# A change to a kernel

A Trainium2 kernel in raw Bass. Each change is traced through the code before it is run; then its result is given, and at the end why.

## The inputs

From the reference program:

~~~python
D_MODEL = 1024
BATCH = 1
SEQ = 512
DEPTH = 2
N_EVEN = (DEPTH + 1) // 2
N_ODD = DEPTH // 2
ALPHA = (2 * DEPTH) ** 0.25
BETA = (8 * DEPTH) ** -0.25
LN_EPS = 1e-5
SC_WIDTH = D_MODEL
SC_KERNEL = 3
SSM_INNER = D_MODEL
SSM_HEADDIM = 64
SSM_HEADS = SSM_INNER // SSM_HEADDIM
SSM_GROUPS = 2
SSM_STATE = 128
SSM_CONV = 4
SSM_CHUNK = 128
SSM_XBC = SSM_INNER + 2 * SSM_GROUPS * SSM_STATE
MIX0_IN = 3 * SC_WIDTH + SSM_INNER + SSM_XBC + SSM_HEADS
MIX0_OUT = SC_WIDTH + SSM_INNER
FOX_HEADS = 16
FOX_HEADDIM = D_MODEL // FOX_HEADS
FOX_WIDTH = FOX_HEADS * FOX_HEADDIM
FOX_IN = 3 * FOX_WIDTH + FOX_HEADS
FOX_BLOCK = 128
D_FF = 2816
FFN_KERNEL = 3
DEPTH_2 = 1
HEAD_DIM = 64
DIFF_HEADS = 8
DIFF_VDIM = 2 * HEAD_DIM
NSA_HEADS = 16
NSA_GROUPS = 4
NSA_HPG = NSA_HEADS // NSA_GROUPS
CMP_BLOCK = 32
CMP_STRIDE = 16
CMP_HIDDEN = 256
SEL_BLOCK = 64
SEL_TOP = 16
WINDOW = 512
FORCED_SCORE = 1e4
D_FF_2 = 4 * D_MODEL
ROPE_THETA = 10000.0
EPS = 1e-6
Q_BLOCK = 128
def setup_inputs(seed=0):
    out = dict(first_inputs(seed))
    for name, value in second_inputs(seed + 1).items():
        if name != "x":
            out[name + "_2"] = value
    return out
def setup_inputs(seed=0):
    import zlib
    import numpy as np
    out = dict(_drawn_inputs(seed))
    spreads = {}
    factors = {'ssm_conv_b': 5.913,
     'ssm_d': 2.97,
     'ssm_norm_g': 8.0,
     'ffn_conv_b': 8.0,
     'ln_mix_g_2': 3.545,
     'diff_q_norm_g_2': 6.493,
     'diff_k_norm_g_2': 6.451,
     'diff_lambda_q1_2': 7.604,
     'diff_lambda_k1_2': 6.443,
     'diff_lambda_q2_2': 3.028,
     'diff_subln_g_2': 7.355,
     'nsa_q_norm_g_2': 8.0,
     'nsa_k_norm_g_2': 8.0,
     'cmp_pos_k_2': 8.0,
     'cmp_pos_v_2': 3.751,
     'ln_mlp_g_2': 3.297}
    for name, (base, spread) in spreads.items():
        noise = np.random.default_rng([zlib.crc32(name.encode()), seed]).standard_normal(out[name].shape)
        drawn = base * np.exp(spread * noise) if base else spread * noise
        out[name] = __import__('jax').numpy.asarray(drawn.astype(out[name].dtype))
    for name, factor in factors.items():
        out[name] = (out[name] * factor).astype(out[name].dtype)
    return out
~~~

## The kernel

This version passes the check below. Parts that the changes do not touch are left out, as marked.

~~~python
import math
from collections import namedtuple
from contextlib import ExitStack
import numpy as np
import concourse.bass as bass
from concourse import mybir
F32, F32R, BF16 = mybir.dt.float32, mybir.dt.float32r, mybir.dt.bfloat16
ALU = mybir.AluOpType
ACT = mybir.ActivationFunctionType
AX = mybir.AxisListType.X
P = 128
SEQ, DM = 512, 1024
NC_ = SEQ // P
KT = DM // P
# ... lines 15 to 17 left out
HEADS, HD = 16, 64
SCALE = HD ** -0.5
# ... lines 20 to 24 left out
CMP_BLOCK, CMP_STRIDE, CMP_HIDDEN = 32, 16, 256
NCMP = (SEQ - CMP_BLOCK) // CMP_STRIDE + 1
NSA_G = 4
# ... lines 28 to 31 left out
def build(nc, A, out):
# ... lines 33 to 35 left out
    def place(name, shape, dt=F32, at=None):
        size = int(np.prod(shape[1:])) * (2 if dt == BF16 else 4)
        if at is None:
            at = cursor[0]
            cursor[0] += (size + 31) // 32 * 32
        return nc.alloc_sbuf_tensor_at(name, shape, dt, offset=at)
# ... lines 42 to 54 left out
    IDF = place("IDF", [P, P])
    ONES = place("ONES", [P, P])
    IDB = place("IDB", [P, P], BF16)
    MROW = place("MROW", [P, P], BF16)
    MCOL = place("MCOL", [P, P], BF16)
# ... lines 60 to 62 left out
    BCP = place("BCP", [P, 768])
    narrow1 = cursor[0]
    SW = [(place("SWH1", [P, KT, 32], F32R), place("SWL1", [P, KT, 32], F32R)),
          (place("SWH2", [P, KT, 48], F32R), place("SWL2", [P, KT, 48], F32R))]
    TINY = place("TINY", [P, 512])
# ... lines 68 to 73 left out
    CPOS = place("CPOS", [P, 2, 16], at=narrow1 + 1024)
# ... lines 75 to 83 left out
    RAW = place("RAW", [P, 2, 1024])
# ... lines 85 to 91 left out
    def a_(name, kb, shape, dt=F32):
        size = int(np.prod(shape[1:])) * (2 if dt == BF16 else 4)
        assert arena + kb * 1024 + size <= nc.sbuf_usable_end, (name, (nc.sbuf_usable_end - arena) / 1024)
        return place(name, shape, dt, at=arena + int(kb * 1024))
    PS = ctx.enter_context(nc.psum_tensor("PS", [P, 8, 512], F32))
# ... lines 97 to 100 left out
    B_DTB, B_ALOG, B_D, B_BF = 0, 16, 32, 48
# ... lines 102 to 104 left out
    hi_ready, lo_ready, unit_done = sem("hi_ready"), sem("lo_ready"), sem("unit_done")
# ... lines 106 to 110 left out
    def lo(dve, b, U, i, u):
# ... lines 112 to 114 left out
    def mm3(pe, o, wh, wl, ah, al, first, last, rhs_is_weight=False):
# ... lines 116 to 171 left out
    def unit_tm(pe, b, U, i, u, banks, k0, before=None, tile_ready=None):
# ... lines 173 to 194 left out
    def kmajor_src(w, tile0=0):
        def src(i, u):
            return rows(w)[:, tile0:, :][:, ds(2 * i, 2), u * 512:(u + 1) * 512]
        return src
    def tm_src(w, col0):
        def src(i, u):
# ... lines 201 to 236 left out
    first, total = {}, 0
    for name, U, bodies, _ in STREAM:
        first[name] = total
# ... lines 240 to 310 left out
    def param_dma(sp):
        for g, r, src, n in PARAM_ROWS:
            sp.dma_start(PROW[r:r + n, g, :], src).then_inc(su.par, 16)
        sp.dma_start(SWR[:, :, 0:16], rows(w0)[:, :, 5632:5648]).then_inc(su.small, 16)
        sp.dma_start(SWR[:, :, 16:32], rows(wf)[:, :, 3072:3088]).then_inc(su.small, 16)
        sp.dma_start(SWR[:, :, 32:80], rows(w2)[:, :, 5632:5680]).then_inc(su.small, 16)
    def broadcast_dma(sp):
        for c, src, n in BCAST:
            sp.dma_start(BCP[:, c:c + n], src[0, :].partition_broadcast(P)).then_inc(su.bc, 16)
# ... lines 320 to 372 left out
    def setup_dve(dve):
        def low(f):
            dve.wait_ge(su.hi, f + 1)
            dve.tensor_tensor(XL[:, f, :], PS[:, 2 + f % 6, :], XH[:, f, :], ALU.subtract).then_inc(su.xl, 1)
        low(0)
        for u in range(2):
            dve.wait_ge(hi_ready, u + 1)
            dve.tensor_tensor(WL[:, u, :], RAW[:, u, :], WH[:, u, :], ALU.subtract).then_inc(lo_ready, 1)
# ... lines 381 to 395 left out
        for to, by in ((C_HG, C_LFG + 8), (C_HB, C_LFB + 8)):
# ... lines 397 to 402 left out
    def narrow_split_dve(dve):
        dve.wait_ge(su.sw, 2)
        dve.tensor_tensor(SW[0][1][:, :, :], SWR[:, :, 0:32], SW[0][0][:, :, :], ALU.subtract).then_inc(su.sw, 1)
        dve.tensor_tensor(SW[1][1][:, :, :], SWR[:, :, 32:80], SW[1][0][:, :, :], ALU.subtract).then_inc(su.sw, 1)
    YH = a_("YH", 0, [P, 16, SEQ], F32R)
    YL = a_("YL", 32, [P, 16, SEQ], F32R)
# ... lines 409 to 413 left out
    ACST = a_("ACST", 116.25, [HEADS, SEQ])
    norm_s = shared("norm", "sq ssq ev var std dg bc tmp hi xl stat root rst z turned y")
    STAT = a_("STAT", 120, [P, 96])
    BN = STAT[:, 0:48].rearrange("p (c u k) -> p c u k", c=NC_, u=2)
    MEAN = STAT[:, 48:56].rearrange("p (c k) -> p c k", c=NC_)
    TOKEN_ROW = a_("TOKEN_ROW", 78, [P, SEQ])
    SDEV, RSTD, SHIFT = STAT[:, 56:60], STAT[:, 60:64], STAT[:, 64:68]
    SQSUM, ROOT, BY_ROOT, BY_TOKEN = STAT[:, 68:72], STAT[:, 72:76], STAT[:, 76:80], STAT[:, 80:84]
    SPARE = STAT[:, 84:88]
    TT = a_("TT", 88, [P, 4, SEQ])
    GBA, GBB = a_("GBA", 109, [P, 2, DM]), a_("GBB", 100, [P, 2, DM])
# ... lines 425 to 427 left out
    def norm_turn():
        return turn(norm_s, stat=NC_, root=NC_, rst=NC_, z=NC_ + 1, turned=KT, tmp=KT, hi=KT, xl=KT)
    def factor_turn():
        return turn(norm_s, y=NC_, root=1, rst=1, dg=1, bc=1, ev=1, tmp=2 * KT)
# ... lines 432 to 436 left out
    def turn_tile(pe, s, src, f, chunks, free=None):
# ... lines 438 to 508 left out
    def high_parts_act(act, s, amid=None):
        for f in range(KT):
            if f == 5 and amid is not None:
                amid(act)
            act.wait_ge(s.tmp, s.at.tmp + f + 1)
            act.activation(XH[:, f, :], TT[:, f % 4, :], ACT.Copy).then_inc(s.hi, 1)
    def tiles_dve(dve, s, g, b, amid=None):
        for f in range(KT + 1):
            if f == 6 and amid is not None:
                amid(dve)
            if f < KT:
# ... lines 520 to 522 left out
                dve.tensor_scalar(TT[:, f % 4, :], PS[:, 4 + f % 4, :], PCOL[:, g + f:g + f + 1], PCOL[:, b + f:b + f + 1],
                                  ALU.mult, ALU.add).then_inc(s.tmp, 1)
            if f:
                k = f - 1
                dve.wait_ge(s.hi, s.at.hi + k + 1)
                dve.tensor_tensor(XL[:, k, :], TT[:, k % 4, :], XH[:, k, :], ALU.subtract).then_inc(s.xl, 1)
# ... lines 529 to 655 left out
    def ffn_up_dve(dve, l, s, rows_loaded):
# ... lines 657 to 660 left out
        def body(i, row=None, chunk=None):
            for u in range(4):
# ... lines 663 to 677 left out
                dve.scalar_tensor_tensor(out=UT[:, u, :], in0=UP[:, u, 2:2 + SEQ], scalar=tap[2],
                                         in1=UT[:, u, :], op0=ALU.mult, op1=ALU.add).then_inc(s.conv, 1)
                if u % 2:
                    dve.wait_ge(s.silu, s.at.silu + j + 3)
# ... lines 682 to 707 left out
    CY = a_("CY", 114.25, [P, SEQ])
    ZS = a_("ZS", 80, [P, 2, SEQ])
    GL = a_("GL", 88, [P, 7, SEQ])
    t64 = [TINY[:, 64 * k:64 * (k + 1)] for k in range(8)]
    def heads4(ap):
        return ap.rearrange("p (c h) -> p c h", c=NC_)
# ... lines 714 to 744 left out
    sd = sems("sd", "tr ev dt e w ln dta t1 scan t2 tot acs exps cb cbt bt xdec st h")
    V_, E_, W_, R_, Q_, LN_, DTA, DTV = t64
# ... lines 747 to 750 left out
    def xbc_pe(pe):
        for n in range(12):
# ... lines 753 to 766 left out
            if n == 6:
                pe.wait_ge(sd.dta, 1)
                for c in range(NC_):
                    last = pe.transpose(PS[0:16, 6, c * P:(c + 1) * P], DTA[:, c * 16:(c + 1) * 16], IDF[:, :])
                last.then_inc(sd.t1, 1)
                pe.matmul(PS[:, 7, 0:64], ONES[:, :], DTA, start=True, stop=True).then_inc(sd.tot, 1)
            if n == 8:
                pe.wait_ge(sd.scan, 1)
                for c in range(NC_):
                    last = pe.transpose(PS[:, 5, c * 16:(c + 1) * 16], ACST[0:16, c * P:(c + 1) * P], IDF[0:16, 0:16])
                last.then_inc(sd.t2, 1)
    def xbc_act(act):
        early_hi(act, first["xbc"], ex)
        for n in range(13):
            if n < 12:
                if n < 2:
                    rest_hi(act, first["xbc"], n)
                else:
                    hi(act, first["xbc"], 4, n // 4, n % 4)
# ... lines 786 to 791 stand in the diff
            if n == 4:
                act.wait_ge(sd.e, 1)
                act.activation(E_, V_, ACT.Abs)
                act.drain()
# ... lines 796 to 804 stand in the diff
    def xbc_dve(dve):
        dve.memset(XP[:, :, 0:3], 0.0)
        dve.drain().then_inc(xb.conv, 4)
        early_lo(dve, first["xbc"], ex)
        for n in range(12):
            if n < 2:
                rest_lo(dve, first["xbc"], n)
            else:
# ... lines 813 to 818 stand in the diff
            q = XQ[:, n % 4, :]
            tap = [PCOL[:, C_SSM + 12 * t + n:C_SSM + 12 * t + n + 1] for t in range(4)]
            dve.tensor_scalar(q, XP[:, n % 4, 0:SEQ], tap[0], PCOL[:, C_SSMB + n:C_SSMB + n + 1], ALU.mult, ALU.add)
            dve.drain()
            for t in (1, 2, 3):
                last = dve.scalar_tensor_tensor(out=q, in0=XP[:, n % 4, t:t + SEQ], scalar=tap[t], in1=q,
                                                op0=ALU.mult, op1=ALU.add)
# ... lines 826 to 828 left out
            if n == 2:
                narrow_dve(dve, nr[0], 4, 16, ACST)
                dve.wait_ge(su.bc, 16 * len(BCAST))
                for r in range(2):
                    dve.tensor_copy(DCOL[64 * r:64 * r + 64, :], BCP[64 * r:64 * r + 64, B_D + r:B_D + 16:2])
            if n == 3:
                dve.wait_ge(sd.dt, 1)
                dve.tensor_tensor(heads4(V_), heads4(PS[:, 5, 0:64]),
                                  BCP[:, B_DTB:B_DTB + 16].unsqueeze(1).to_broadcast([P, NC_, 16]), ALU.add)
                dve.drain().then_inc(sd.e, 1)
            if n == 4:
                dve.wait_ge(sd.w, 1)
# ... lines 841 to 855 stand in the diff
                                           0.0, ALU.mult, ALU.add)
                dve.drain().then_inc(sd.scan, 1)
# ... lines 858 to 869 left out
    N_GATE, N_Z, N_OUT = 24, 8, 8
    TURNS = {0: (0, 1, 2), 1: (3, 4), 2: (5, 6, 7), 3: (8, 9)}
    ga = sems("ga", "copied ch y hi lo")
    zg = sems("zg", "silu u")
    gn = [turn(norm_s, ev=1, sq=4, ssq=2, var=1, std=1, dg=1, bc=1, tmp=4, hi=4, xl=4) for _ in range(GROUPS)]
    def mixer_unit_pe(pe, n):
        if n < N_GATE:
# ... lines 877 to 879 left out
            else:
                pe.wait_ge((ga.copied, ga.ch, ga.y)[k], j)
            unit_fm(pe, first["gate"], 6, n // 6, n % 6, PS[:, k, :], XH, XL)
        elif n < N_GATE + N_Z:
            j = n - N_GATE
            if j < 2:
                pe.wait_ge((ga.copied, ga.ch)[j], KT)
            else:
                pe.wait_ge(zg.silu, j - 1)
            unit_fm(pe, first["z"], 2, j // 2, j % 2, PS[:, j % 2, :], XH, XL)
        else:
            half, i = divmod(n - N_GATE - N_Z, 4)
# ... lines 892 to 898 stand in the diff
            pe.wait_ge(lo_ready, first["out0a"] + 4 * half + i + 1)
            for k in range(2):
# ... lines 901 to 906 stand in the diff
    def mixer_pe(pe):
        for n in range(N_GATE + N_Z + N_OUT):
# ... lines 909 to 911 left out
            for t in TURNS.get(n, ()):
# ... lines 913 to 915 left out
                for c in range(NC_):
                    last = pe.transpose(PS[:, 3 + t % 4, c * P:(c + 1) * P], xbc_dst(t)[:, c * P:(c + 1) * P], IDF[:, :])
# ... lines 918 to 939 left out
            if 8 <= n < 24 and n % 2 == 0:
# ... lines 941 to 947 left out
                for hh in range(2):
                    half = slice(HD * hh, HD * hh + HD)
# ... lines 950 to 958 stand in the diff
                k = (n - 9) // 2
                pe.wait_ge(sh.m, k + 1)
# ... lines 961 to 987 left out
            if z in (6, 10):
                s = gn[z // 10]
                pe.wait_ge(s.dg, s.at.dg + 1)
                if z == 10:
                    pe.wait_ge(gn[0].tmp, gn[0].at.tmp + 4)
                pe.matmul(PS[:, 7, :], ONES[:, :], GL[:, 6, :], start=True, stop=True).then_inc(s.bc, 1)
    def mixer_stream(fn, e, n):
        if n < N_GATE:
            fn(e, first["gate"], 6, n // 6, n % 6)
        elif n < N_GATE + N_Z:
            fn(e, first["z"], 2, (n - N_GATE) // 2, n % 2)
        else:
            fn(e, first["out0a"], 4, (n - N_GATE - N_Z) // 4, n % 4)
# ... lines 1001 to 1010 stand in the diff
                    act.activation(BT[:, :, (t - 8) * P:(t - 7) * P], PS[:, 3 + t % 4, :].rearrange("p (c t) -> p c t", c=NC_),
                                   ACT.Copy).then_inc(sd.bt, 1)
# ... lines 1013 to 1016 left out
            if 9 <= n < 25 and n % 2 == 1:
# ... lines 1018 to 1021 left out
                for hh in range(2):
                    for c in range(NC_):
                        col = c * 16 + 2 * k + hh
                        last = act.activation(EM[:, hh, c * P:(c + 1) * P], PS[:, 3 + hh, c * P:(c + 1) * P], ACT.Exp,
# ... lines 1026 to 1031 stand in the diff
                act.wait_ge(zg.u, j + 1)
                if j >= 4:
                    act.wait_ge(gn[0].ssq, gn[0].at.ssq + (j - 4) // 2 + 1)
# ... lines 1035 to 1043 left out
            if z in (7, 11):
                s, g = gn[z // 11], z // 11
                for f in range(4):
                    act.wait_ge(s.tmp, s.at.tmp + f + 1)
# ... lines 1048 to 1059 stand in the diff
                act.activation(ZS[:, z % 2, :], PS[:, z % 2, :], ACT.Silu).then_inc(zg.silu, 1)
    def per_head(ap):
        return ap.unsqueeze(2).to_broadcast([P, HEADS, HD])
    def by_head(ap):
        return ap.rearrange("p (h d) -> p h d", h=HEADS)
    def head_columns_dve(dve):
        for r in range(4):
            q = slice(32 * r, 32 * r + 32)
            c = 32 * r + r // 2
            dve.tensor_copy(HSEL[q, :, r // 2], IDF[q, c:c + 16:2]).then_inc(sh.sel, 1)
    def pair_columns_dve(dve, k):
        if k >= 2:
            dve.wait_ge(sh.bc, k - 1)
        dve.tensor_copy(PSEL[:, k % 2, :].rearrange("p (a d) -> p a d", a=2),
                        HSEL[:, k, :].unsqueeze(2).to_broadcast([P, 2, HD])).then_inc(sh.sel, 1)
# ... lines 1075 to 1081 left out
    def state_dve(dve, c):
# ... lines 1083 to 1089 left out
        if c:
            dve.tensor_tensor(HS[:, c, :], HS[:, c, :], new, ALU.add)
        else:
            dve.tensor_copy(HS[:, c, :], new)
        dve.drain().then_inc(sd.h, 1)
    def mixer_dve(dve):
        dve.memset(CHP[:, 0:2], 0.0)
# ... lines 1097 to 1106 stand in the diff
                    dve.tensor_tensor(XDT[:, :, t * P:(t + 1) * P].rearrange("p c (h d) -> p c h d", h=2),
                                      PS[:, 3 + t % 4, :].rearrange("p (c h d) -> p c h d", c=NC_, h=2),
                                      heads4(DTV)[:, :, 2 * t:2 * t + 2].unsqueeze(3).to_broadcast([P, NC_, 2, HD]),
# ... lines 1110 to 1117 left out
            if 9 <= n < 25 and n % 2 == 1:
                k = (n - 9) // 2
                dve.wait_ge(sh.e, k + 1)
# ... lines 1121 to 1126 stand in the diff
                dve.wait_ge(sd.tr, 10 + k + 1)
                dve.tensor_tensor(YT[:, P:SEQ], PS[:, 6, P:SEQ], EAS[:, P:SEQ], ALU.mult)
                dve.scalar_tensor_tensor(out=y, in0=y, scalar=DCOL[:, k:k + 1], in1=PS[:, 5, :], op0=ALU.mult,
                                         op1=ALU.add)
                dve.drain().then_inc(sh.y, 1)
                dve.tensor_tensor(XSF[:, k, P:SEQ], XSF[:, k, P:SEQ], YT[:, P:SEQ], ALU.add)
                dve.drain()
            if z in (6, 10):
# ... lines 1135 to 1138 left out
                dve.tensor_tensor(GL[:, 6, :].rearrange("p (c t) -> p c t", c=NC_),
                                  IDF[:, :].unsqueeze(1).to_broadcast([P, NC_, P]),
                                  GL[:, 5, 4:4 + NC_].unsqueeze(2).to_broadcast([P, NC_, P]), ALU.mult).then_inc(s.dg, 1)
            if z in (7, 11):
                s, g = gn[z // 11], z // 11
                dve.wait_ge(s.bc, s.at.bc + 1)
                for f in range(4):
                    q = 4 * g + f
                    dve.tensor_tensor(XSF[:, q, :], XSF[:, q, :], PS[:, 7, :], ALU.mult).then_inc(s.tmp, 1)
                dve.drain()
                for f in range(4):
                    q = 4 * g + f
                    dve.wait_ge(s.hi, s.at.hi + f + 1)
                    dve.scalar_tensor_tensor(out=YL[:, 8 + q, :], in0=XSF[:, q, :], scalar=PCOL[:, C_NG + q:C_NG + q + 1],
                                             in1=YH[:, 8 + q, :], op0=ALU.mult, op1=ALU.subtract).then_inc(s.xl, 1)
            mixer_stream(lo, dve, n)
            if 6 <= n < 22 and n % 2 == 0:
                pair_columns_dve(dve, (n - 6) // 2)
            if n < N_GATE and n % 3 == 1:
                j = n // 3
                dve.wait_ge(ga.copied, j + 1)
# ... lines 1160 to 1165 stand in the diff
                for t in (1, 2):
# ... lines 1167 to 1174 stand in the diff
                dve.tensor_tensor(CY[:, :], CT[:, :], PS[:, 2, :], ALU.mult).then_inc(ga.y, 1)
            if 0 <= z < KT:
                dve.wait_ge(zg.silu, z + 1)
                dve.tensor_tensor(XSF[:, z, :], XSF[:, z, :], ZS[:, z % 2, :], ALU.mult).then_inc(zg.u, 1)
# ... lines 1179 to 1190 left out
    def tm_copies(act, name, s, dst, q):
        act.wait_ge(unit_done, first[name] + 4 * q + 4)
        for c in range(NC_):
            act.activation(dst[:, c, 512 * q:512 * q + 512], PS[:, 4 * (q % 2) + c, :], ACT.Copy).then_inc(s.left, 1)
    def tm_act(act, name, s, dst, beside=None):
# ... lines 1196 to 1202 left out
    def foxqk_pe(pe):
        name, s = "foxqk", fq
        def body(i):
            if at_start(i, 0):
                unit_pair(pe, first[name], (PS[:, 0, :], PS[:, 1, :]), tiles_pe(pe, n1, X))
            else:
                for u in range(2):
                    pe.wait_ge(s.left, s.at.left + 2 * i + u + 1)
                    unit_fm(pe, first[name], 2, i, u, PS[:, u, :], XH, XL)
                    if isinstance(i, int) and u == 0:
                        narrow_turn_pe(pe, nr[1], 4, 16, NCUM).then_inc(fg.f, 1)
# ... lines 1214 to 1227 left out
        chunk, at = PTAT[b]
# ... lines 1229 to 1238 left out
        for hh in range(2):
# ... lines 1240 to 1266 left out
        for hh, b, at in CHUNKS[chunk]:
# ... lines 1268 to 1304 left out
    def pair_exps_act(act, s, t, sub, Px, chunks=5):
# ... lines 1306 to 1403 left out
    fg = sems("fg", "f w ln sp t1")
    fa = pair_turn(KT)
    def foxqk_act(act):
        def step(i, u):
            ring_step(hi, act, "foxqk", i, u)
            act.wait_ge(unit_done, first["foxqk"] + 2 * i + u + 1)
        for i in range(4):
            for u in range(2):
                step(i, u)
                act.activation(QT[:, 2 * i + u, :], PS[:, u, :], ACT.Copy, scale=SCALE).then_inc(fq.left, 1)
                if (i, u) == (1, 1):
                    act.wait_ge(fg.w, 1)
                    act.activation(E_, V_, ACT.Abs)
                    act.drain()
                    act.activation(E_, E_, ACT.Exp, scale=-1.0).then_inc(fg.ln, 1)
                elif (i, u) == (2, 1):
                    act.wait_ge(fg.w, 2)
                    act.activation(LN_, W_, ACT.Ln).then_inc(fg.ln, 1)
# ... lines 1422 to 1428 left out
    def foxqk_stage_dve(dve):
        def body(i):
            for u in range(2):
# ... lines 1432 to 1441 left out
                elif n == 2:
                    dve.wait_ge(fg.f, 1)
                    dve.tensor_tensor(heads4(V_), heads4(PS[:, 5, 0:64]),
                                      BCP[:, B_BF:B_BF + 16].unsqueeze(1).to_broadcast([P, NC_, 16]), ALU.add)
                    dve.drain()
                    dve.tensor_scalar(V_, V_, -1.0, None, ALU.mult)
                    dve.drain().then_inc(fg.w, 1)
                elif n == 4:
                    dve.wait_ge(fg.ln, 1)
                    softplus_dve_b(dve, V_, E_, W_, R_, Q_)
                    dve.drain().then_inc(fg.w, 1)
                elif n == 6:
                    dve.wait_ge(fg.ln, 2)
# ... lines 1455 to 1467 stand in the diff
                pair_scores_pe(pe, fa, 0, sub, *fox_operands)
        elif n == 7:
            pair_scores_pe(pe, fa, 0, 2, *fox_operands)
    def fox_begin_act(act, n):
        if n == 5:
            for sub in range(2):
                pair_exps_act(act, fa, 0, sub, PB)
        elif n == 6:
# ... lines 1476 to 1482 stand in the diff
        dve.tensor_tensor_scan(NCUM[:, :], ONE16[:, :], PS[0:16, 5, :], 0.0, ALU.mult, ALU.add)
        dve.drain()
        for r in (0, HD):
            dve.tensor_copy(NC2[r:r + 16, :], NCUM[:, :])
        dve.drain()
        for r in (0, HD):
            dve.tensor_tensor(NC2[r + 32:r + 48, :], NCUM[:, :], NC2[0:16, :], ALU.subtract)
        for r in range(4):
            q = slice(32 * r, 32 * r + 32)
# ... lines 1492 to 1500 stand in the diff
                    pair_weights_dve(dve, fa, 0, sub)
            elif n == 6:
                pair_maxima_dve(dve, fa, 0, 2)
                pair_weights_dve(dve, fa, 0, 2)
# ... lines 1505 to 1535 left out
    def rope_chunk(dve, t, out_, nh, RAB, c, ss, TMP):
        h = HD // 2
        tmp = TMP[:, 0:nh * HD].rearrange("p (h d) -> p h d", h=nh)
        dve.tensor_tensor(t, t, ss.unsqueeze(2).to_broadcast([P, nh, HD]), ALU.mult)
        dve.drain()
        for a, b in ((0, h), (h, 0)):
            dve.tensor_tensor(tmp[:, :, a:a + h], t[:, :, b:b + h],
                              RAB[:, c, 1, a:a + h].unsqueeze(1).to_broadcast([P, nh, h]), ALU.mult)
        dve.drain()
        dve.tensor_tensor(t, t, RAB[:, c, 0, :].unsqueeze(1).to_broadcast([P, nh, HD]), ALU.mult)
        dve.drain()
        if len(out_.shape) == 4:
            t, tmp = (a.unsqueeze(2).to_broadcast([P, nh, 2, HD]) for a in (t, tmp))
        dve.tensor_tensor(out_, t, tmp, ALU.add)
        dve.drain()
    def head_ss_chunk(dve, t, ss, TMP):
        _, nh, w = t.shape
        tmp = TMP[:, 0:nh * w].rearrange("p (h d) -> p h d", h=nh)
        dve.tensor_tensor(tmp, t, t, ALU.mult)
        dve.drain()
        dve.tensor_reduce(ss, tmp, AX, ALU.add)
        dve.drain()
# ... lines 1558 to 1561 left out
    def per(ap, n):
        return ap.rearrange("p (h d) -> p h d", h=n)
    TQ = a_("TQ", 0, [P, NC_, DM])
    TK = a_("TK", 16, [P, NC_, DM])
    DV = a_("DV", 32, [P, NC_, DM])
    DQF = a_("DQF", 48, [P, KT, SEQ])
    DKF = a_("DKF", 64, [P, KT, SEQ])
# ... lines 1569 to 1584 left out
    def dturn_pe(pe, tiles, bank):
        for k in tiles:
            src, f = (TQ, k) if k < KT else (TK, k - KT)
# ... lines 1588 to 1590 left out
    def dturned_act(act, tiles, bank):
        for k in tiles:
            dst, f, scale = (DQF, k, SCALE) if k < KT else (DKF, k - KT, 1.0)
            act.wait_ge(rd.tr, rd.at.tr + k + 1)
            act.activation(dst[:, f, :], PS[:, bank + f % 4, :], ACT.Copy, scale=scale).then_inc(rd.ev, 1)
# ... lines 1596 to 1621 left out
    def dproj_act(act):
        load_table(act, TABD)
        for n in range(24):
# ... lines 1625 to 1630 left out
            elif u == 3:
                dst = (TQ, TK, DV)[body // 2]
# ... lines 1633 to 1661 left out
    def dss_dve(dve, halves):
        for h in halves:
            t, ss, _ = dhalf(h)
# ... lines 1665 to 1669 left out
    def drope_dve(dve, h):
        t, ss, c = dhalf(h)
# ... lines 1672 to 1725 left out
        for b, at in DCHUNKS[chunk]:
# ... lines 1727 to 1832 left out
    KN = [a_("KSN", 56, [P, NC_, NSA_G * HD]), a_("KWN", 60, [P, NC_, NSA_G * HD])]
    KS2 = a_("KS2", 8, [P, NC_, NSA_G, 2, HD])
    KW2 = [a_("KW2A", 32, [P, 2, NSA_G, 2, HD]), a_("KW2B", 56, [P, 2, NSA_G, 2, HD])]
# ... lines 1836 to 1838 left out
    TABN, RABN, TMPN = a_("TABN", 72, [P, NC_, 2, HD]), a_("RABN", 74, [P, NC_, 2, HD]), a_("TMPN", 76, [P, DM])
    CW = [a_("CWK", 40, [P, 16, CMP_HIDDEN]), a_("CWV", 56, [P, 16, CMP_HIDDEN])]
    GFM = a_("GFM", 80, [P, SEQ])
    KC2 = a_("KC2", 80, [P, NSA_G, SEQ])
    CKT = a_("CKT", 80, [P, 4, 2, HD])
    RABKN = [a_("RABKS", 82, [P, NC_, 2, HD]), a_("RABKW", 84, [P, NC_, 2, HD])]
    CMASK = a_("CMASK", 86, [P, NC_, 32])
    RH = a_("RH", 24, [P, 16, P])
# ... lines 1847 to 1854 left out
    def keys_twice(b, c):
        return KW2[c // 2][:, c % 2, :, :, :] if b else KS2[:, c, :, :, :]
    lf = turn(left_s, left=20)
    sl, rq, rk = turn(rope_s, ss=1, rt=1), turn(rope_s, tab=1, ss=2, rt=2, rope=8, tr=8, ev=8), \
# ... lines 1859 to 1920 left out
    def cscores_pe(pe, groups):
        for g in groups:
            for k in range(2 * NC_):
                qb, j = divmod(k, 2)
                for r in range(2):
                    half = slice(r * HD, (r + 1) * HD)
# ... lines 1927 to 2048 left out
    def cmp_shift_act(act, n, groups):
        for g in groups:
            half, bank = slice((g % 2) * HD, (g % 2 + 1) * HD), 2 * n + g // 2
# ... lines 2052 to 2065 left out
    def mix2_act(act):
        mix2_dma(act)
        for n in range(STEPS2):
# ... lines 2069 to 2076 left out
            if n == 6:
                act.wait_ge(r0.bc, r0.at.bc + 1)
                act.activation(TOKEN_ROW[:, :], PS[:, 3, :], ACT.Copy).then_inc(r0.ev, 1)
# ... lines 2080 to 2086 left out
            elif n == 4:
                act.wait_ge(sl.ss, sl.at.ss + 1)
                act.activation(TINY[:, 224:256], TINY[:, 192:224], ACT.Sqrt, bias=EPS[:, 1:2], scale=1.0 / P).then_inc(sl.rt, 1)
# ... lines 2090 to 2114 left out
            elif n == 18:
                act.wait_ge(cm.ss, 1)
# ... lines 2117 to 2124 left out
            elif n == 21:
                act.wait_ge(cm.kt, 1)
                act.activation(KCF[:, :, :], PS[:, 0, 0:P].rearrange("p (g n) -> p g n", g=NSA_G), ACT.Copy).then_inc(cm.kcf, 1)
# ... lines 2128 to 2151 left out
    def subln_dve(dve, step):
        def head(c):
            return per(OD[:, c, :], 8)
        if step < NC_:
            head_ss_chunk(dve, head(step), TINY[:, 192 + 8 * step:200 + 8 * step], TMPN)
            if step == NC_ - 1:
                dve.drain().then_inc(sl.ss, 1)
# ... lines 2159 to 2168 left out
    def query_half(h):
        body, c = divmod(h, NC_)
        return per(TQ[:, c, 512 * body:512 * body + 512], 8), TINY[:, 64 * body + 8 * c:64 * body + 8 * c + 8], c
    def query_ss_dve(dve, halves):
        for h in halves:
            t, ss, _ = query_half(h)
            head_ss_chunk(dve, t, ss, TMPN)
    def query_rope_dve(dve, h):
        t, ss, c = query_half(h)
        rope_chunk(dve, t, t, 8, RABN, c, ss, TMPN)
        dve.drain().then_inc(rq.rope, 1)
    def rope_inverse_dve(dve, s, k, c0, n):
        dve.wait_ge(s.rt, s.at.rt + k + 1)
# ... lines 2182 to 2205 stand in the diff
        dve.tensor_copy(CKT[:, 0, 0, :], PS[:, 1, 0:HD])
        dve.drain()
        dve.tensor_tensor(CKT[:, 0, 1, :], CKT[:, 0, 0, :], CKT[:, 0, 0, :], ALU.mult)
        dve.drain()
        dve.tensor_reduce(LAM[:, 6:7], CKT[:, 0, 1, :], AX, ALU.add).then_inc(cm.ss, 1)
# ... lines 2211 to 2250 left out
    def cweights_dve(dve):
        total, inv, scale = (TINY[:, 256 + k * NCH:256 + (k + 1) * NCH] for k in (1, 2, 3))
        dve.wait_ge(ca.ex, NSA_G)
# ... lines 2254 to 2269 left out
    def mix2_dve(dve):
        for n in range(STEPS2):
            if GA < n < GB and n % 2:
                jj = (n - GA) // 2
                dve.wait_ge(unit_done, b2 + n + 1)
                dve.tensor_tensor(GD[:, jj, :], PS[:, 5 + 2 * (jj % 2), :], TOKEN_ROW[:, :], ALU.mult).then_inc(r0.tmp, 1)
            elif n >= GC:
                dve.wait_ge(unit_done, b2 + n + 1)
                dve.tensor_tensor(SGN[:, n - GC, :], PS[:, gate2_bank(n - GC), :], TOKEN_ROW[:, :], ALU.mult).then_inc(r0.tmp, 1)
            lo(dve, b2, 0, 0, n)
            if n == 4:
                dve.tensor_tensor(TOKEN_ROW[:, :].rearrange("p (c t) -> p c t", c=NC_),
                                  IDF[:, :].unsqueeze(1).to_broadcast([P, NC_, P]),
                                  BY_ROOT.unsqueeze(2).to_broadcast([P, NC_, P]), ALU.mult).then_inc(r0.dg, 1)
            if n == STEPS2 - 2:
                for sub in range(2):
                    pair_maxima_dve(dve, na, 0, sub)
            jj = (n - GA) // 2 - 1
# ... lines 2288 to 2294 stand in the diff
                subln_dve(dve, n)
            if n == 1:
                narrow_dve(dve, nr[2], 4, 48, GFM)
            elif 8 <= n <= 11:
                for f in ((0, 1, 2), (3, 4, 5), (6, 7), ())[n - 8]:
                    dve.wait_ge(sp2.hi, f + 1)
                    dve.scalar_tensor_tensor(out=YDL[:, f, :], in0=PS[:, 4 + f % 4, :], scalar=PCOL[:, C_SUB:C_SUB + 1],
                                             in1=YDH[:, f, :], op0=ALU.mult, op1=ALU.subtract).then_inc(sp2.lo, 1)
# ... lines 2303 to 2305 left out
                if n == 11:
                    dve.drain().then_inc(rq.ss, 1)
# ... lines 2308 to 2318 left out
            elif n == 18:
                cmp_key_ss_dve(dve)
                query_ss_dve(dve, (6, 7))
                dve.drain().then_inc(rq.ss, 1)
# ... lines 2323 to 2338 left out
            elif n == 34:
                cweights_dve(dve)
# ... lines 2341 to 2359 stand in the diff
        pool.wait_ge(sp2.tr, KT)
        pool.memset(RH[:, :, :], 0.0)
# ... lines 2362 to 2366 left out
        rope_tables_pool(pool, RABKN[0], TABN, B_GAIN["ks"], rk.tab)
        rope_tables_pool(pool, RABKN[1], TABN, B_GAIN["kw"], rk.tab)
# ... lines 2369 to 2407 left out
    mg = sems("mg", "free y hi lo")
# ... lines 2409 to 2425 left out
    def merge_dve(dve):
        early_lo(dve, first["merge"], em)
        for jj in range(KT):
# ... lines 2429 to 2432 left out
            dve.wait_ge(unit_done, first["merge"] + jj + 1)
            dve.tensor_tensor(MT[:, jj % 2, :], SGN[:, jj, :], PS[:, jj, :], ALU.mult).then_inc(mg.free, 1)
            dve.drain()
            dve.tensor_tensor(MT[:, jj % 2, :], MT[:, jj % 2, :], GD[:, jj, :], ALU.add).then_inc(mg.y, 1)
            dve.wait_ge(mg.hi, jj + 1)
            dve.tensor_tensor(MXL[:, jj, :], MT[:, jj % 2, :], MXH[:, jj, :], ALU.subtract).then_inc(mg.lo, 1)
# ... lines 2439 to 2442 left out
    def mlp_up(name, s, bank, after=None, free=None, added=None, beside=None):
# ... lines 2444 to 2454 left out
        def f_act(act):
            act.drain().then_inc(s.relu, 2)
            def body(i):
                for u in range(2):
                    ring_step(hi, act, name, i, u)
                    act.wait_ge(unit_done, first[name] + 2 * i + u + 1)
# ... lines 2461 to 2637 left out
    def _(sp):
        x_part(sp, 0, 0, su.xa)
        for name, U, bodies, src in STREAM:
            b = first[name]
            def body(i, tail=False):
                for u in range(U):
# ... lines 2644 to 2656 left out
                    dst = RAW[:, slot, :].rearrange("p (k c) -> p k c", k=s.shape[1])
# ... lines 2658 to 2695 left out
def constants():
    half = HD // 2
# ... lines 2698 to 2719 left out
~~~

## The check

Each version is built for the chip and then run in the instruction-level simulator with its race detector on. The run must end, and the outputs must be finite and agree with the reference within bounds. A version can fail by a data race, a semaphore race, a deadlock, NaN or inf, wrong values, a read of memory that it has not written, or a refusal by the build. The simulator fills memory that was never written with NaN and refuses most reads of bytes that still belong to an earlier tile.

## Change 1, to the kernel above

~~~diff
--- before.py
+++ after.py
@@ -786,6 +786,9 @@
                 act.wait_ge(unit_done, first["xbc"] + n + 1)
                 act.wait_ge(xb.conv, n + 1 if n < 4 else n - 3 + 4)
                 act.activation(XP[:, n % 4, 3:3 + SEQ], PS[:, n % 4, :], ACT.Copy).then_inc(xb.copied, 1)
+            if n == 5:
+                act.wait_ge(sd.ln, 1)
+                act.activation(LN_, W_, ACT.Ln).then_inc(sd.ln, 1)
             if n >= 1:
                 act.wait_ge(xb.conv, 4 + n)
                 act.activation(xbc_dst(n - 1), XQ[:, (n - 1) % 4, :], ACT.Silu).then_inc(xb.free, 1)
@@ -796,9 +799,6 @@
                 act.activation(E_, E_, ACT.Exp, scale=-1.0)
                 act.activation(BCP[:, 752:768], BCP[:, B_ALOG:B_ALOG + 16], ACT.Exp)
                 act.drain().then_inc(sd.w, 1)
-            if n == 5:
-                act.wait_ge(sd.ln, 1)
-                act.activation(LN_, W_, ACT.Ln).then_inc(sd.ln, 1)
             if n == 10:
                 act.wait_ge(sd.acs, 1)
                 act.activation(DEC[:, 0:2, :], DEC[:, 0:2, :], ACT.Exp).then_inc(sd.exps, 1)
@@ -813,6 +813,14 @@
                 lo(dve, first["xbc"], 4, n // 4, n % 4)
             if n == 0:
                 params_dve(dve)
+            if n == 5:
+                dve.wait_ge(sd.ln, 2)
+                dve.tensor_tensor(DTV, R_, LN_, ALU.add)
+                dve.drain()
+                dve.scalar_tensor_tensor(out=heads4(DTA), in0=heads4(DTV), scalar=-1.0,
+                                         in1=BCP[:, B_ALOG:B_ALOG + 16].unsqueeze(1).to_broadcast([P, NC_, 16]),
+                                         op0=ALU.mult, op1=ALU.mult)
+                dve.drain().then_inc(sd.dta, 1)
             dve.wait_ge(xb.copied, n + 1)
             if n >= 4:
                 dve.wait_ge(xb.free, n - 3)
@@ -841,15 +849,7 @@
                 dve.tensor_copy(BCP[:, B_ALOG:B_ALOG + 16], BCP[:, 752:768])
                 softplus_dve_b(dve, V_, E_, W_, R_, Q_)
                 dve.drain().then_inc(sd.ln, 1)
-            if n == 5:
-                dve.wait_ge(sd.ln, 2)
-                dve.tensor_tensor(DTV, R_, LN_, ALU.add)
-                dve.drain()
-                dve.scalar_tensor_tensor(out=heads4(DTA), in0=heads4(DTV), scalar=-1.0,
-                                         in1=BCP[:, B_ALOG:B_ALOG + 16].unsqueeze(1).to_broadcast([P, NC_, 16]),
-                                         op0=ALU.mult, op1=ALU.mult)
-                dve.drain().then_inc(sd.dta, 1)
-            if n == 7:
+            if n == 6:
                 dve.wait_ge(sd.t1, 1)
                 for c in range(NC_):
                     dve.tensor_tensor_scan(ACST[0:16, c * P:(c + 1) * P], ONES[0:16, :], PS[0:16, 6, c * P:(c + 1) * P],
@@ -892,7 +892,7 @@
             if i == 0 and half == 0:
                 pe.wait_ge(ga.hi, KT)
                 pe.wait_ge(ga.lo, KT)
-                pe.wait_ge(zg.silu, KT)
+                pe.wait_ge(zg.silu, KT - 1)
             if i == 0 and half == 1:
                 pe.wait_ge(gn[1].tmp, gn[1].at.tmp + 4)
             slot = i % 2
@@ -901,6 +901,8 @@
                 for c in range(NC_):
                     w = slice(k * 512, (k + 1) * 512)
                     t = slice(c * P, (c + 1) * P)
+                    if half == 0 and i == 0 and k == 0 and c == 1:
+                        pe.wait_ge(zg.silu, KT)
                     last = mm3(pe, PS[:, bank_of(0, half, c), :], WH[:, slot, w], WL[:, slot, w], YH[:, 2 * i + k, t],
                                YL[:, 2 * i + k, t], i == 0 and k == 0, False, rhs_is_weight=True)
             last.then_inc(unit_done, 1)
@@ -950,9 +952,8 @@
                     pe.matmul(PS[:, 3 + hh, :], HSEL[half, k, hh:hh + 1].to_broadcast([HD, P]), AC2[half, :],
                               start=True, stop=False)
                 for hh in range(2):
-                    for c in range(NC_):
-                        pe.matmul(PS[:, 3 + hh, c * P:(c + 1) * P], IDB[:, :], MCOL[:, :], start=False,
-                                  stop=c == NC_ - 1)
+                    pe.matmul(PS[:, 3 + hh, :], IDB[:, :], MCOL[:, :].unsqueeze(1).to_broadcast([P, NC_, P]), start=False,
+                              stop=True)
                 pe.wait_ge(sh.sel, 5 + k + 1)
                 pe.matmul(PS[:, 7, P:SEQ], PSEL[:, k % 2, :], AC2[:, P:SEQ], start=True, stop=True).then_inc(sh.bc, 1)
             if 8 <= n < 24 and n % 2 == 1:
@@ -1001,10 +1002,6 @@
     def mixer_act(act):
         for n in range(N_GATE + N_Z + N_OUT):
             z = n - N_GATE
-            if n and n % 3 == 0 and n <= N_GATE:
-                j = n // 3 - 1
-                act.wait_ge(ga.y, j + 1)
-                act.activation(YH[:, j, :], CY[:, :], ACT.Copy).then_inc(ga.hi, 1)
             if n == 4:
                 for t in (8, 9):
                     act.wait_ge(sd.tr, t + 1)
@@ -1026,6 +1023,10 @@
                                               bias=DEC[:, 2, col:col + 1])
                 act.wait_ge(sh.y, k)
                 act.activation(EAS[:, P:SEQ], PS[:, 7, P:SEQ], ACT.Exp).then_inc(sh.e, 1)
+            if n and n % 3 == 0 and n <= N_GATE:
+                j = n // 3 - 1
+                act.wait_ge(ga.y, j + 1)
+                act.activation(YH[:, j, :], CY[:, :], ACT.Copy).then_inc(ga.hi, 1)
             if 1 <= z <= KT:
                 j = z - 1
                 s = gn[j // 4]
@@ -1048,12 +1049,17 @@
                     q = 4 * g + f
                     act.activation(YH[:, 8 + q, :], XSF[:, q, :], ACT.Copy,
                                    scale=PCOL[:, C_NG + q:C_NG + q + 1]).then_inc(s.hi, 1)
+            if z == KT - 1:
+                act.wait_ge(unit_done, first["z"] + z + 1)
+                if z >= 2:
+                    act.wait_ge(zg.u, z - 1)
+                act.activation(ZS[:, z % 2, :], PS[:, z % 2, :], ACT.Silu).then_inc(zg.silu, 1)
             mixer_stream(hi, act, n)
             if n < N_GATE and n % 3 == 0:
                 act.wait_ge(unit_done, first["gate"] + n + 1)
                 act.wait_ge(ga.ch, n // 3)
                 act.activation(CSB[:, :], PS[:, 0, :], ACT.Copy).then_inc(ga.copied, 1)
-            if 0 <= z < KT:
+            if 0 <= z < KT - 1:
                 act.wait_ge(unit_done, first["z"] + z + 1)
                 if z >= 2:
                     act.wait_ge(zg.u, z - 1)
@@ -1097,10 +1103,6 @@
         dve.wait_ge(sd.exps, 1)
         for n in range(N_GATE + N_Z + N_OUT):
             z = n - N_GATE
-            if n and n % 3 == 0 and n <= N_GATE:
-                j = n // 3 - 1
-                dve.wait_ge(ga.hi, j + 1)
-                dve.tensor_tensor(YL[:, j, :], CY[:, :], YH[:, j, :], ALU.subtract).then_inc(ga.lo, 1)
             for t in TURNS.get(n - 1, ()):
                 if t < KT:
                     dve.wait_ge(sd.tr, t + 1)
@@ -1121,6 +1123,10 @@
                 for hh in range(2):
                     last = dve.tensor_tensor(EM[:, hh, :], EM[:, hh, :], CBT[:, k // 4, :], ALU.mult)
                 last.then_inc(sh.m, 1)
+            if n and n % 3 == 0 and n <= N_GATE:
+                j = n // 3 - 1
+                dve.wait_ge(ga.hi, j + 1)
+                dve.tensor_tensor(YL[:, j, :], CY[:, :], YH[:, j, :], ALU.subtract).then_inc(ga.lo, 1)
             if 10 <= n < 26 and n % 2 == 0:
                 k = (n - 10) // 2
                 y = XSF[:, k, :]
@@ -1160,6 +1166,8 @@
                 dve.wait_ge(unit_done, first["gate"] + n + 1)
                 dve.tensor_tensor(CHP[:, 2:2 + SEQ], CSB[:, :], PS[:, 1, :], ALU.mult)
                 dve.drain().then_inc(ga.ch, 1)
+            if n < N_GATE and n % 3 == 2:
+                j = n // 3
                 tap = [PCOL[:, C_SC + 8 * t + j:C_SC + 8 * t + j + 1] for t in range(3)]
                 dve.tensor_scalar(CT[:, :], CHP[:, 0:SEQ], tap[0], None, ALU.mult)
                 dve.drain()
@@ -1167,8 +1175,6 @@
                     dve.scalar_tensor_tensor(out=CT[:, :], in0=CHP[:, t:t + SEQ], scalar=tap[t], in1=CT[:, :],
                                              op0=ALU.mult, op1=ALU.add)
                     dve.drain()
-            if n < N_GATE and n % 3 == 2:
-                j = n // 3
                 dve.wait_ge(unit_done, first["gate"] + n + 1)
                 if j:
                     dve.wait_ge(ga.hi, j)
@@ -1455,13 +1461,14 @@
                     dve.tensor_tensor(DTA, R_, LN_, ALU.add).then_inc(fg.sp, 1)
         loop(dve, "foxqk", body, peel=4)
     def foxv_stage_pe(pe):
-        pe.wait_ge(fg.sp, 1)
-        for c in range(NC_):
-            last = pe.transpose(PS[0:16, 5, c * P:(c + 1) * P], DTA[:, c * 16:(c + 1) * 16], IDF[:, :])
-        last.then_inc(fg.t1, 1)
         tm_pe(pe, "foxv", fv, "fm", None, fox_begin_pe)
     def fox_begin_pe(pe, n):
-        if n == 6:
+        if n == 1:
+            pe.wait_ge(fg.sp, 1)
+            for c in range(NC_):
+                last = pe.transpose(PS[0:16, 5, c * P:(c + 1) * P], DTA[:, c * 16:(c + 1) * 16], IDF[:, :])
+            last.then_inc(fg.t1, 1)
+        elif n == 6:
             pe.wait_ge(fg.sp, 2)
             pe.wait_ge(fv.left, fv.at.left + 4)
             for sub in range(2):
@@ -1476,7 +1483,7 @@
             pair_exps_act(act, fa, 0, 2, PB)
     def foxv_stage_act(act):
         tm_act(act, "foxv", fv, VT, fox_begin_act)
-    def foxv_stage_dve(dve):
+    def forget_sums_dve(dve):
         dve.memset(ONE16[:, :], 1.0)
         dve.drain()
         dve.wait_ge(fg.t1, 1)
@@ -1492,9 +1499,12 @@
             c = 32 * r + r // 2
             dve.tensor_copy(SEL[q, :, :], IDF[q, c:c + 16:2].unsqueeze(2).to_broadcast([32, KT, P]))
         dve.drain().then_inc(fg.sp, 1)
+    def foxv_stage_dve(dve):
         for n in range(8):
             ring_step(lo, dve, "foxv", n // 4, n % 4)
-            if n == 5:
+            if n == 0:
+                forget_sums_dve(dve)
+            elif n == 5:
                 for sub in range(2):
                     pair_maxima_dve(dve, fa, 0, sub)
                 for sub in range(2):
@@ -2182,24 +2192,40 @@
         dve.reciprocal(TINY[:, c0:c0 + n], TINY[:, c0 + n:c0 + 2 * n])
         dve.drain()
     def keys_ss_dve(dve, b):
-        for c in range(NC_):
-            head_ss_chunk(dve, per(KN[b][:, c, :], 4), TINY[:, 128 + 32 * b + 4 * c:132 + 32 * b + 4 * c], TMPN)
+        head_ss_chunk(dve, KN[b][:, :, :].rearrange("p c (g d) -> p (c g) d", g=NSA_G),
+                      TINY[:, 128 + 32 * b:144 + 32 * b], TMPN)
         dve.drain().then_inc(rk.ss, 1)
-    def keys_rope_dve(dve, b, chunks):
-        for c in chunks:
-            t = per(KN[b][:, c, :], 4)
-            rope_chunk(dve, t, keys_twice(b, c), 4, RABKN[b], c, TINY[:, 128 + 32 * b + 4 * c:132 + 32 * b + 4 * c], TMPN)
-            dve.drain().then_inc(rk.rope, 1)
+    def keys_rope_dve(dve, b, c):
+        h, n = HD // 2, 2 * NSA_G
+        t, tmp = KN[b][:, c:c + 2, :], TMPN[:, 0:n * HD].rearrange("p (c w) -> p c w", c=2)
+        t_by_head, tmp_by_head = (a.rearrange("p c (g d) -> p (c g) d", g=NSA_G) for a in (t, tmp))
+        t_by_chunk, tmp_by_chunk = (a.rearrange("p c (g d) -> p c g d", g=NSA_G) for a in (t, tmp))
+        ss = TINY[:, 128 + 32 * b + 4 * c:136 + 32 * b + 4 * c]
+        dve.tensor_tensor(t_by_head, t_by_head, ss.unsqueeze(2).to_broadcast([P, n, HD]), ALU.mult)
+        dve.drain()
+        for a, f in ((0, h), (h, 0)):
+            dve.tensor_tensor(tmp_by_chunk[:, :, :, a:a + h], t_by_chunk[:, :, :, f:f + h],
+                              RABKN[b][:, c:c + 2, 1, a:a + h].unsqueeze(2).to_broadcast([P, 2, NSA_G, h]), ALU.mult)
+        dve.drain()
+        dve.tensor_tensor(t_by_chunk, t_by_chunk, RABKN[b][:, c:c + 2, 0, :].unsqueeze(2).to_broadcast([P, 2, NSA_G, HD]),
+                          ALU.mult)
+        dve.drain()
+        twice = (KW2[c // 2][:, :, :, :, :] if b else KS2[:, c:c + 2, :, :, :]).rearrange("p c g a d -> p (c g) a d")
+        dve.tensor_tensor(twice, t_by_head.unsqueeze(2).to_broadcast([P, n, 2, HD]),
+                          tmp_by_head.unsqueeze(2).to_broadcast([P, n, 2, HD]), ALU.add)
+        dve.drain().then_inc(rk.rope, 2)
     def cmp_blocks_dve(dve, n):
         dve.wait_ge(cm.kc2, n + 1)
         if n:
             dve.wait_ge(cm.hid, 1)
         else:
             dve.wait_ge(cm.rz, 1)
-        for k in range(16):
-            dst = RH[:, k, :].rearrange("p (g n) -> p g n", g=NSA_G)[:, :, 0:NCMP]
-            src = KC2[:, :, 2 * k:2 * k + CMP_STRIDE * (NCMP - 1) + 1:CMP_STRIDE]
-            dve.tensor_scalar(dst, src, CPOS[:, n, k:k + 1], None, ALU.add)
+        src = KC2[:, :, :].rearrange("p g (n k two) -> p k g n two", k=8, two=2)
+        for k in range(2):
+            dst = RH[:, 8 * k:8 * k + 8, :].rearrange("p k (g n) -> p k g n", g=NSA_G)[:, :, :, 0:NCMP]
+            dve.tensor_tensor(dst, src[:, :, :, k:k + NCMP, 0],
+                              CPOS[:, n, 8 * k:8 * k + 8].unsqueeze(2).unsqueeze(3).to_broadcast([P, 8, NSA_G, NCMP]),
+                              ALU.add)
         dve.drain().then_inc(cm.rh, 1)
     def cmp_key_ss_dve(dve):
         dve.wait_ge(cm.out, 1)
@@ -2288,7 +2314,7 @@
             if n % 2 == 0 and 0 <= jj < KT:
                 dve.wait_ge(gd.sig, jj + 1)
                 dve.tensor_tensor(GD[:, jj, :], GD[:, jj, :], PS[:, 4 + 2 * (jj % 2), :], ALU.mult).then_inc(gd.y, 1)
-            if n == 3:
+            if n == 2:
                 dve.wait_ge(cm.pos, 1)
                 dve.tensor_copy(CPOS[:, :, :], PS[:, 6, 0:32].rearrange("p (n k) -> p n k", n=2)).then_inc(cm.cpos, 1)
             if n < 2 * NC_:
@@ -2341,19 +2367,18 @@
             elif n == 35:
                 dve.wait_ge(rk.tab, rk.at.tab + 2)
                 rope_inverse_dve(dve, rk, 0, 128, 16)
-                keys_rope_dve(dve, 0, (0, 1))
+                keys_rope_dve(dve, 0, 0)
             elif n == 36:
                 cscale_dve(dve)
             elif n == 37:
-                keys_rope_dve(dve, 0, (2, 3))
+                keys_rope_dve(dve, 0, 2)
             elif n == 38:
                 left_of(dve, 3, 4)
                 keys_ss_dve(dve, 1)
+                rope_inverse_dve(dve, rk, 1, 160, 16)
+                keys_rope_dve(dve, 1, 0)
             elif n == 39:
-                rope_inverse_dve(dve, rk, 1, 160, 16)
-                keys_rope_dve(dve, 1, (0, 1))
-            elif n == 40:
-                keys_rope_dve(dve, 1, (2, 3))
+                keys_rope_dve(dve, 1, 2)
     def mix2_pool(pool):
         pool.wait_ge(tabs, 32)
         rope_tables_pool(pool, RABN, TABN, B_GAIN["nq"], rq.tab)
~~~

### Trace

1. The hunks, in order.
   - xbc_act and xbc_dve: the `n == 5` blocks (LN_, DTV, DTA, sd.ln, sd.dta) run earlier within the step, and the scan (bank 6, ACST) moves from n 7 to 6.
   - Mixer PE: the zg.silu wait becomes KT-1, with KT before `c == 1`. The four MCOL matmuls become one with a broadcast operand (banks 3, 4).
   - Mixer ACT and DVE: the YH/YL copies go after the exponentials, Silu for z = 7 goes before `mixer_stream(hi, ...)`, and the CT taps move to n%3 == 2.
   - foxv: the DTA transposes (bank 5) move to callback n 1, and the DVE sums go behind lo(0).
   - mix2: keys_ss, keys_rope and cmp_blocks are merged into wider instructions, CPOS moves to n 2, and key ropes move to n 38 and 39.

2. xbc, could the new order deadlock? ACT n=4 waits sd.e 1, set in DVE n=3, and then sets sd.w 1. DVE n=4 waits sd.w 1 and sets sd.ln 1. ACT n=5 first does its XP copy (xb.copied 6), then waits sd.ln 1 and raises sd.ln to 2. DVE n=5 waits sd.ln 2, then xb.copied 6, which is already given. DTA is drained before sd.dta. No cycle.

3. The scan at n=6 waits sd.t1 1, set by PE in its `if n == 6` after sd.dta 1, which DVE gave at n=5. DVE n=6 has already needed xb.copied 7, hence PE unit 6. PE n=6 asks nothing printed of DVE's n=6 scan. sd.scan is taken at PE n=8. ACST was used by narrow_dve at n=2, long before. Closed.

4. Silu for z=7 before hi(31): does ACT wait for unit 31 before casting its weights? That depends on which unit hi(n) casts; its body is left out. setup_dve does the low parts of two units in advance: `dve.wait_ge(hi_ready, u + 1)` for u in 0, 1. mix2_dve does `dve.wait_ge(unit_done, b2 + n + 1)` before `lo(dve, b2, 0, 0, n)`. A unit needs its own low part (`lo_ready, first["out0a"] + 4 * half + i + 1`), so lo(n) must serve a later unit, two ahead by the priming and the two slots. hi is primed by the same two. So unit 31 was cast at step 29, and the wait is met.

5. The remaining Silu waits: zg.u >= 6 comes from DVE z=5. The earlier j=6 block in the same ACT step already waited zg.u 7. The gn[0].tmp and gn[0].hi exchange precedes Silu on ACT, as it precedes the ZS product on DVE. zg.silu 8 follows and DVE z=7 proceeds.

6. PE out0a: z units alternate banks 0 and 1, so j=6 sits in bank 0 and j=7 in bank 1. Silu count 7 frees bank 0, count 8 frees bank 1. The first trip, c=0, writes bank_of(0, 0, 0); c=1 waits for 8. The bank_of line is left out. If c counts banks from 0, the order is right: the Trainium skill's PSUM page says two engines in one bank and quadrant collide, and here bank 1 is touched only after count 8. All later k reuse that wait.

7. The MCOL matmul: is the operand legal? Its columns are 4 × 128 = 512 fp32, which is one 2 KiB bank, the limit the PSUM page gives. The stride-0 dim lies in the moving operand; bank 3+hh was started by the HSEL matmul over all 512 columns, and start=False adds in each. Values equal the four pieces, and stop falls once per bank.

8. YH/YL after the exponentials. At n=9 ACT waits sh.y 0; at n=15 (k=3) it waits sh.y 3, given by DVE n=14. Then it does YH, ga.hi. DVE n=15 waits sh.e 4 first, then ga.hi 5: the same order as ACT. At n=24, j=7, ga.y 8 came from DVE n=23. CY is rewritten at n=3j+5 on DVE, after the YL read at n=3j+3, and waits ga.hi. PE at n=9 needs ga.copied 3, given by ACT n=6. No cycle.

9. CT taps at n%3 == 2: CHP was written and drained at n=3j+1, and is next written at 3j+4. CT has a drain after each tap before CY reads it. j is n//3 both times. Closed.

10. foxv: does anything overwrite bank 5 before the scan reads it? tm_copies puts q=0 in banks 0-3 and q=1 in 4-7, so bank 5 is first rewritten by unit 4. By step 4 unit 4 needs lo(2), at DVE n=2, behind forget_sums_dve at n=0, which drains after its scan. Ordered. Could PE hang? Callback n=1 comes no later than unit 2; units 0 and 1 are primed, and lo(0) for unit 2 precedes the sums. fg.sp 1 is from foxqk, and fg.sp 2 is awaited only at n=6. Good.

11. keys_ss: KN is [P, 4, 256], and (c g) merges since 256 = 4 × 64. The shape is [P, 16, 64], filling TMPN's 1024 columns; sums go to TINY 128:144 or 160:176, where rope_inverse expects them. One rk.ss increment per b.

12. keys_rope, c=0 and c=2: ss is 128:136, then 136:144. RABKN broadcast is [P, 2, 4, 32], three free dims, as in the old rope_chunk's [P, nh, 2, HD] output. KS2's chunk step of 512 = 4 × 128 merges to 8 heads; KW2[0] and KW2[1] are picked by c//2. Drains separate each dependent pair.

13. cmp_blocks: the old index is 2k + 16i. The new one is 16(i + kk) + 2k' with k = 8kk + k': 2(8kk + k') + 16i, identical. The last is 16·31 + 14 = 510 < 512. Destination slots 8kk + k' match, and columns 0:31 of each 32 are written; column 31 keeps the pool memset. The CPOS broadcast has steps 1, 0, 0. Both inputs start at partition 0.

14. CPOS at n=2: its bytes are narrow1+1024, the old SWL1, dead after the fox narrow product; the narrow product at n=1 of mix2 reads w2's pair. Two units of lookahead let PE reach step 3 while DVE waits cm.pos. The PE line is left out.

15. n=38: DVE sets rk.ss, then waits rk.rt 2 in the same step. Could ACT be held by DVE? ACT's line for that root is left out. At steps 38 or 39, hi needs only units served by lo(37) or earlier, so the ring does not hold it. Elsewhere `cmp_key_ss_dve` and ACT's `cm.ss` wait share n=18. Nothing printed makes a cycle.

16. No printed line yields a fault. The riskiest places are the root wait at n=38 and bank_of in step 6, both resting partly on omitted lines. The riskiest traced access, Silu ahead of hi(31), is closed by the two units of lookahead, for which mix2_dve's `wait_ge(unit_done, b2 + n + 1)` before lo(n) is the printed evidence. The forecast is a pass; a hang at n=38 would be the likeliest failure.

Verdict before the run: it passes the check (chance of passing: 80 in 100).

### Result

The version read memory that it had not written, or went out of bounds.

~~~text
RuntimeError: Attempt to read data for sbuf tensor TOKEN_ROW_92 (id: 49) accessed memory that's potentially conflicting with
  - TMPN_157 (line 41, 
~~~

## Trying a fix

The message says that a read of `TOKEN_ROW` touched bytes that conflict with `TMPN`. `TMPN` starts at 76 KiB and holds 1024 fp32 columns, so it ends at 80. `TOKEN_ROW` takes 78 to 80, the same bytes as columns 512 to 1023. `subln_dve` may fill them at n below 4, before `TOKEN_ROW` is written at n 4 and 6. Afterwards `mix2_dve` reads `TOKEN_ROW` for `GD` and `SGN`. The old `keys_ss_dve` used 4 × 64 = 256 columns per chunk; the merged call squares 16 × 64 = 1024 and overwrites the live row. Step 11 counted these columns but missed the overlap. The repair tried here keeps each square within 512 columns: two chunks per call do that, as the query halves and the merged `keys_rope_dve` already do. Moving either tile would rest on left-out placements.

~~~diff
--- before.py
+++ after.py
@@ -2193,6 +2193,7 @@
         dve.drain()
     def keys_ss_dve(dve, b):
-        head_ss_chunk(dve, KN[b][:, :, :].rearrange("p c (g d) -> p (c g) d", g=NSA_G),
-                      TINY[:, 128 + 32 * b:144 + 32 * b], TMPN)
+        for c in (0, 2):
+            head_ss_chunk(dve, KN[b][:, c:c + 2, :].rearrange("p c (g d) -> p (c g) d", g=NSA_G),
+                          TINY[:, 128 + 32 * b + 4 * c:136 + 32 * b + 4 * c], TMPN)
         dve.drain().then_inc(rk.ss, 1)
     def keys_rope_dve(dve, b, c):
~~~

Each call now squares 8 × 64 = 512 columns, which end at 78 KiB where `TOKEN_ROW` begins. The two calls fill 16 sums, and `head_ss_chunk` drains before the second reuses `TMPN`. `rk.ss` still rises once per b, so no count changes. What remains is a second fault that the first one hid, most likely the wait on `rk.rt` in the same step n 38, whose ACT line is left out. Chance of passing: 87 in 100.

The patched version passed the check.

The run confirms that squares kept within 512 columns remove the fault, and no second fault showed, so the risk feared at n 38 did not appear; the patched version was not run on a chip. The patch cures the fault. It gives up part of the change: the four calls per b that the change made one are now two, each with its own drains. No other printed call that the change widened reaches `TOKEN_ROW`.

## Why change 1 failed

Bytes may be written through one tile placed by offset only while no other tile over them holds values still to be read, and a call touches only the columns that its shape gives. head_ss_chunk writes `TMP[:, 0:nh * w]`, so nh * w decides how far a call reaches. Before the change, w was 64 and nh was 4 for keys and 8 for the query halves, and that width kept the row safe, as no wait or offset did.

The message does not name the reading instruction or say which b wrote. A chip would be harmed (not run): by the code, the SGN products read the overwritten row, and the gates made from them would be scaled by squares of keys.

The trace in hindsight. Step 11 went wrong. It computed the decisive number, "filling TMPN's 1024 columns", and stopped at TMPN's own bound, assuming that a tile's whole declared range was free. Comparing that range with the printed `a_("TOKEN_ROW", 78, [P, SEQ])`, then looking for readers, would have found `PS[:, gate2_bank(n - GC), :], TOKEN_ROW[:, :]` in mix2_dve.

Step 12's merged rope takes 2 × 4 × 64 = 512 columns and stays clear, so that step stands. Step 16's "No printed line yields a fault" is false. The hang at n = 38 that it feared was not what the run reported, and the patched version, which keeps that order, passed.

To carry over. When merged calls widen the part of a scratch tile that they write, compare the new byte range with every tile placed at a fixed offset over it, and check whether any of those is still to be read.
